# Expert-unit loops with the last turn peeled, its spans read before the loop and its token lists loaded into a separate buffer

A Trainium2 kernel in raw Bass, reviewed for correctness before it was run.

## The reference

~~~python
import math
import jax, jax.numpy as jnp
from jax import lax
import numpy as np
D_MODEL = 1024
BATCH = 1
SEQ = 1024
DEPTH = 1
EPS = 1e-6
MEM_LEN = 256
SSM_WIDTH = D_MODEL // 2
SSM_GROUP = 16
SSM_GROUPS = SSM_WIDTH // SSM_GROUP
SSM_STATE = 64
SGU_WIDTH = D_MODEL // 2
SGU_HEADS = 4
SGU_HEAD_DIM = SGU_WIDTH // SGU_HEADS
CHUNK = 128
XA_HEADS = 4
XA_HEAD_DIM = 128
XA_WIDTH = XA_HEADS * XA_HEAD_DIM
N_BRANCHES = 3
BRANCH_WIDTH = 512
IN_COLS = SSM_WIDTH + 2 * SGU_WIDTH + XA_WIDTH
N_GROUPS = 8
EXPERTS_PER_GROUP = 8
N_EXPERTS = N_GROUPS * EXPERTS_PER_GROUP
TOP_K = 2
D_FF_EXPERT = D_MODEL // 2
MOE_BLOCK = 128
kernel_name = "hybrid_s5_gmlp_memxattn_hmoe"
def rmsnorm(x, g):
    xf = x.astype(jnp.float32)
    y = xf * lax.rsqrt(jnp.mean(xf * xf, axis=-1, keepdims=True) + EPS)
    return (y * g.astype(jnp.float32)).astype(x.dtype)
def s5_ssm(u, lam_re, lam_im, log_dt, b_re, b_im, c_re, c_im, d_skip):
    f32 = jnp.float32
    bsz, s, _ = u.shape
    uf = u.astype(f32).reshape(bsz, s, SSM_GROUPS, SSM_GROUP)
    lam = lax.complex(lam_re.astype(f32), lam_im.astype(f32))
    dt = jnp.exp(log_dt.astype(f32))[:, None]
    lam_bar = jnp.exp(lam * dt)
    b = lax.complex(b_re.astype(f32), b_im.astype(f32))
    b_bar = ((lam_bar - 1.0) / lam)[..., None] * b
    bu = lax.complex(jnp.einsum('bsgh,gph->bsgp', uf, jnp.real(b_bar)),
                     jnp.einsum('bsgh,gph->bsgp', uf, jnp.imag(b_bar)))
    a = jnp.broadcast_to(lam_bar, bu.shape)
    def combine(left, right):
        a_l, x_l = left
        a_r, x_r = right
        return a_r * a_l, a_r * x_l + x_r
    _, states = lax.associative_scan(combine, (a, bu), axis=1)
    y = (jnp.einsum('bsgp,ghp->bsgh', jnp.real(states), c_re.astype(f32))
         - jnp.einsum('bsgp,ghp->bsgh', jnp.imag(states), c_im.astype(f32)))
    y = y + d_skip.astype(f32).reshape(SSM_GROUPS, SSM_GROUP) * uf
    return y.reshape(bsz, s, SSM_WIDTH).astype(u.dtype)
def spatial_gating(u, v, g_sgu, w_spatial, b_spatial):
    bsz, s, _ = v.shape
    v = rmsnorm(v, g_sgu)
    vc = v.reshape(bsz, s // CHUNK, CHUNK, SGU_HEADS, SGU_HEAD_DIM)
    mask = jnp.tril(jnp.ones((CHUNK, CHUNK), dtype=bool))
    w = jnp.where(mask, w_spatial, jnp.zeros_like(w_spatial))
    sv = jnp.einsum('hts,bcshd->bcthd', w, vc) + b_spatial.T[None, None, :, :, None]
    return u * sv.reshape(bsz, s, SGU_WIDTH)
def memory_cross_attention(q, mem_n, w_kv):
    bsz, s, _ = q.shape
    k, v = jnp.split(mem_n @ w_kv, 2, axis=-1)
    qh = q.reshape(bsz, s, XA_HEADS, XA_HEAD_DIM)
    kh = k.reshape(bsz, -1, XA_HEADS, XA_HEAD_DIM)
    vh = v.reshape(bsz, -1, XA_HEADS, XA_HEAD_DIM)
    scores = jnp.einsum('bshd,bmhd->bhsm', qh, kh).astype(jnp.float32) * (XA_HEAD_DIM ** -0.5)
    p = jax.nn.softmax(scores, axis=-1).astype(vh.dtype)
    o = jnp.einsum('bhsm,bmhd->bshd', p, vh)
    return o.reshape(bsz, s, XA_WIDTH)
def hybrid_mixer(h, mem, g_mix, g_mem, w_in, w_gate, b_gate, lam_re, lam_im, log_dt,
                 b_re, b_im, c_re, c_im, d_skip, w_glu, b_glu, g_sgu, w_spatial, b_spatial,
                 w_kv, w_branch, w_out):
    bsz, s, d = h.shape
    n = rmsnorm(h, g_mix)
    proj = n @ w_in
    x_ssm = proj[..., :SSM_WIDTH]
    uv = jax.nn.gelu(proj[..., SSM_WIDTH:SSM_WIDTH + 2 * SGU_WIDTH])
    q = proj[..., SSM_WIDTH + 2 * SGU_WIDTH:]
    y_s = jax.nn.gelu(s5_ssm(x_ssm, lam_re, lam_im, log_dt, b_re, b_im, c_re, c_im, d_skip))
    glu_a, glu_b = jnp.split(y_s @ w_glu + b_glu, 2, axis=-1)
    y_a = glu_a * jax.nn.sigmoid(glu_b)
    u, v = jnp.split(uv, 2, axis=-1)
    y_b = spatial_gating(u, v, g_sgu, w_spatial, b_spatial)
    y_c = memory_cross_attention(q, rmsnorm(mem, g_mem), w_kv)
    ys = jnp.stack([y_a, y_b, y_c], axis=2)
    br = jnp.einsum('bsic,icd->bsid', ys, w_branch)
    gates = jax.nn.sigmoid(n @ w_gate + b_gate).reshape(bsz, s, N_BRANCHES, d)
    merged = jnp.sum(gates * br, axis=2)
    return merged @ w_out
def hierarchical_moe(x, w_group, b_group, w_router, b_router, w1, w3, w2):
    bsz, s, d = x.shape
    t = bsz * s
    xf = x.reshape(t, d)
    group_logits = (xf @ w_group).astype(jnp.float32) + b_group.astype(jnp.float32)
    group_probs = jax.nn.softmax(group_logits, axis=-1)
    g_idx = jnp.argmax(group_logits, axis=-1)
    g_w = jnp.take_along_axis(group_probs, g_idx[:, None], axis=-1)[:, 0]
    all_logits = ((xf @ w_router).astype(jnp.float32) + b_router.astype(jnp.float32))
    all_logits = all_logits.reshape(t, N_GROUPS, EXPERTS_PER_GROUP)
    e_logits = jnp.take_along_axis(all_logits, g_idx[:, None, None], axis=1)[:, 0]
    top_vals, top_loc = lax.top_k(e_logits, TOP_K)
    e_w = jax.nn.softmax(top_vals, axis=-1)
    expert_ids = g_idx[:, None] * EXPERTS_PER_GROUP + top_loc
    weights = g_w[:, None] * e_w
    flat_e = expert_ids.reshape(-1)
    flat_tok = jnp.repeat(jnp.arange(t), TOP_K)
    flat_w = weights.reshape(-1)
    order = jnp.argsort(flat_e)
    sorted_e = flat_e[order]
    sorted_tok = flat_tok[order]
    sorted_w = flat_w[order]
    counts = jnp.bincount(flat_e, length=N_EXPERTS)
    padded = (counts + MOE_BLOCK - 1) // MOE_BLOCK * MOE_BLOCK
    start = jnp.cumsum(counts) - counts
    block_end = jnp.cumsum(padded)
    pstart = block_end - padded
    dest = pstart[sorted_e] + (jnp.arange(t * TOP_K) - start[sorted_e])
    n_blocks = -(-(t * TOP_K) // MOE_BLOCK) + N_EXPERTS
    buf = jnp.zeros((n_blocks * MOE_BLOCK, d), x.dtype).at[dest].set(xf[sorted_tok])
    block_expert = jnp.searchsorted(block_end, jnp.arange(n_blocks) * MOE_BLOCK, side='right')
    block_expert = jnp.minimum(block_expert, N_EXPERTS - 1)
    def expert_block(args):
        xb, e = args
        return (jax.nn.silu(xb @ w1[e]) * (xb @ w3[e])) @ w2[e]
    yb = lax.map(expert_block, (buf.reshape(n_blocks, MOE_BLOCK, d), block_expert))
    y_sorted = yb.reshape(-1, d)[dest] * sorted_w[:, None].astype(x.dtype)
    y = jnp.zeros((t, d), x.dtype).at[sorted_tok].add(y_sorted)
    return y.reshape(bsz, s, d)
def setup_inputs(seed: int = 0) -> dict:
    key = jax.random.key(seed)
    ks = iter(jax.random.split(key, 32))
    L = DEPTH
    f32 = jnp.float32
    def nrm(shape, scale):
        return jax.random.normal(next(ks), shape, f32) * scale
    def gain(shape):
        return 1.0 + nrm(shape, 0.01)
    x = nrm((BATCH, SEQ, D_MODEL), 1.0)
    mem = nrm((BATCH, MEM_LEN, D_MODEL), 1.0)
    g_mix = gain((L, D_MODEL))
    g_mem = gain((L, D_MODEL))
    w_in = nrm((L, D_MODEL, IN_COLS), D_MODEL ** -0.5)
    w_gate = nrm((L, D_MODEL, N_BRANCHES * D_MODEL), D_MODEL ** -0.5)
    b_gate = nrm((L, N_BRANCHES * D_MODEL), 0.01)
    lam_re = -0.5 + nrm((L, SSM_GROUPS, SSM_STATE), 0.01)
    lam_im = (jnp.pi * jnp.arange(SSM_STATE, dtype=f32))[None, None, :] + nrm((L, SSM_GROUPS, SSM_STATE), 0.01)
    log_dt = jax.random.uniform(next(ks), (L, SSM_GROUPS), f32, minval=math.log(1e-3), maxval=math.log(1e-1))
    b_re = nrm((L, SSM_GROUPS, SSM_STATE, SSM_GROUP), (2 * SSM_GROUP) ** -0.5)
    b_im = nrm((L, SSM_GROUPS, SSM_STATE, SSM_GROUP), (2 * SSM_GROUP) ** -0.5)
    c_re = nrm((L, SSM_GROUPS, SSM_GROUP, SSM_STATE), (2 * SSM_STATE) ** -0.5)
    c_im = nrm((L, SSM_GROUPS, SSM_GROUP, SSM_STATE), (2 * SSM_STATE) ** -0.5)
    d_skip = nrm((L, SSM_WIDTH), 1.0)
    w_glu = nrm((L, SSM_WIDTH, 2 * SSM_WIDTH), SSM_WIDTH ** -0.5)
    b_glu = nrm((L, 2 * SSM_WIDTH), 0.01)
    g_sgu = gain((L, SGU_WIDTH))
    w_spatial = nrm((L, SGU_HEADS, CHUNK, CHUNK), 0.5 * CHUNK ** -0.5)
    b_spatial = gain((L, SGU_HEADS, CHUNK))
    w_kv = nrm((L, D_MODEL, 2 * XA_WIDTH), D_MODEL ** -0.5)
    w_branch = nrm((L, N_BRANCHES, BRANCH_WIDTH, D_MODEL), BRANCH_WIDTH ** -0.5)
    w_out = nrm((L, D_MODEL, D_MODEL), D_MODEL ** -0.5)
    g_ffn = gain((L, D_MODEL))
    w_group = nrm((L, D_MODEL, N_GROUPS), D_MODEL ** -0.5)
    b_group = nrm((L, N_GROUPS), 0.01)
    w_router = nrm((L, D_MODEL, N_EXPERTS), D_MODEL ** -0.5)
    b_router = nrm((L, N_EXPERTS), 0.01)
    w1 = nrm((L, N_EXPERTS, D_MODEL, D_FF_EXPERT), D_MODEL ** -0.5)
    w3 = nrm((L, N_EXPERTS, D_MODEL, D_FF_EXPERT), D_MODEL ** -0.5)
    w2 = nrm((L, N_EXPERTS, D_FF_EXPERT, D_MODEL), D_FF_EXPERT ** -0.5)
    g_final = gain((D_MODEL,))
    return {"x": x, "mem": mem, "g_mix": g_mix, "g_mem": g_mem, "w_in": w_in,
            "w_gate": w_gate, "b_gate": b_gate, "lam_re": lam_re, "lam_im": lam_im,
            "log_dt": log_dt, "b_re": b_re, "b_im": b_im, "c_re": c_re, "c_im": c_im,
            "d_skip": d_skip, "w_glu": w_glu, "b_glu": b_glu, "g_sgu": g_sgu,
            "w_spatial": w_spatial, "b_spatial": b_spatial, "w_kv": w_kv,
            "w_branch": w_branch, "w_out": w_out, "g_ffn": g_ffn, "w_group": w_group,
            "b_group": b_group, "w_router": w_router, "b_router": b_router,
            "w1": w1, "w3": w3, "w2": w2, "g_final": g_final}
def reference(x, mem, g_mix, g_mem, w_in, w_gate, b_gate, lam_re, lam_im, log_dt, b_re, b_im,
              c_re, c_im, d_skip, w_glu, b_glu, g_sgu, w_spatial, b_spatial, w_kv, w_branch,
              w_out, g_ffn, w_group, b_group, w_router, b_router, w1, w3, w2, g_final):
    h = x
    for l in range(DEPTH):
        h = h + hybrid_mixer(h, mem, g_mix[l], g_mem[l], w_in[l], w_gate[l], b_gate[l],
                             lam_re[l], lam_im[l], log_dt[l], b_re[l], b_im[l], c_re[l],
                             c_im[l], d_skip[l], w_glu[l], b_glu[l], g_sgu[l], w_spatial[l],
                             b_spatial[l], w_kv[l], w_branch[l], w_out[l])
        h = h + hierarchical_moe(rmsnorm(h, g_ffn[l]), w_group[l], b_group[l], w_router[l],
                                 b_router[l], w1[l], w3[l], w2[l])
    return rmsnorm(h, g_final)
_drawn_inputs = setup_inputs
def setup_inputs(seed=0):
    import zlib
    import numpy as np
    out = dict(_drawn_inputs(seed))
    spreads = {}
    factors = {'g_mix': 7.347,
     'g_mem': 8.0,
     'b_gate': 8.0,
     'lam_re': 64.0,
     'lam_im': 15.854,
     'log_dt': 26.055,
     'b_re': 30.8,
     'b_im': 15.333,
     'c_re': 20.574,
     'c_im': 24.789,
     'b_glu': 21.645,
     'g_sgu': 8.0,
     'b_spatial': 7.808,
     'g_ffn': 5.304,
     'b_group': 4.051,
     'b_router': 21.876,
     'g_final': 33.547}
    for name, (base, spread) in spreads.items():
        noise = np.random.default_rng([zlib.crc32(name.encode()), seed]).standard_normal(out[name].shape)
        drawn = base * np.exp(spread * noise) if base else spread * noise
        out[name] = __import__('jax').numpy.asarray(drawn.astype(out[name].dtype))
    for name, factor in factors.items():
        out[name] = (out[name] * factor).astype(out[name].dtype)
    return out
~~~

## The kernel before

This version passed the check below.

Parts that the change does not touch are left out, as marked.

~~~python
from contextlib import ExitStack
import math
import concourse.bass as bass
from concourse import mybir
F32 = mybir.dt.float32
I32 = mybir.dt.int32
U32 = mybir.dt.uint32
ALU = mybir.AluOpType
ACT = mybir.ActivationFunctionType
AX = mybir.AxisListType
P = 128
D = 1024
KD = D // P
T = 1024
NT = T // P
HALF = 512
MEM = 256
NM = MEM // P
W = 512
KW = W // P
HEADS = 4
G = 32
GH = 16
NP_ = 64
PAIRS = G // 2
STEP = 8
CH = T // STEP
QUADS = 4
QP = PAIRS // QUADS
NG, PER = 8, 8
E = NG * PER
FF = 512
CAP = 32
QUARTERS = P // CAP
SLOTS = 4
TURNS = E // SLOTS
COLS = T // CAP
OUTS = 4
UNITS = E + 2 * T // CAP
SLOT_UNITS = TURNS + 2 * T // CAP
FIRST = 1000
LIGHT = 8
SPREAD_OVER = E - SLOTS - LIGHT
SPREAD = 47
ROUTES = E + NG
TILE_PAIRS = KD // 2
SETS = 3 * TILE_PAIRS
PRODUCTS = 7
BLENDS = 4 * SETS
EPS = 1e-6
N_SSM, N_BIAS = 12, 6
UP_INC = 16 * 2
ANG, SIN, COS = 14, 30, 32
ROUND = 1.5 * 2 ** 23
TURN_MID = 0.0019350051879882812
TURN_LOW = 2 * math.pi - 6.28125 - TURN_MID
QK_SCALE = 128 ** -0.5
# ... lines 58 to 62 left out
class Steps:
    def __init__(self, eng, sem):
        self.eng, self.sem, self.base, self.n = eng, sem, 0, 0
    def __call__(self, ins):
        ins.then_inc(self.sem, 1)
        self.n += 1
        self.eng.wait_ge(self.sem, self.base + self.n)
    def enter(self, i, per):
        self.kept = self.base + self.n
        self.base, self.n = self.kept + i * per, 0
# ... lines 73 to 75 left out
def program(nc, x, mem, g_mix, g_mem, w_in, w_gate, b_gate, lam_re, lam_im, log_dt, b_re, b_im,
# ... lines 77 to 79 left out
    with ctx:
        def sb(name, shape, dt=F32):
            return ctx.enter_context(nc.sbuf_tensor(name, shape, dt))
        def sem(name):
            return ctx.enter_context(nc.semaphore(name))
        act_bank = [ctx.enter_context(nc.psum_tensor(f"act_bank{i}", [P, 512], F32)) for i in range(4)]
        dve_bank = [ctx.enter_context(nc.psum_tensor(f"dve_bank{i}", [P, 512], F32)) for i in range(4)]
# ... lines 87 to 125 left out
        XC = mid_store[:, 0:4096].rearrange("c (g n) -> c g n", g=G)
# ... lines 127 to 129 left out
        YC = unit[5][:, :].rearrange("c (s z q g h) -> c z q s g h", s=STEP, z=2, q=QUADS, g=QP)
        YC_phase = unit[5][:, :].rearrange("c (s w) -> c s w", s=STEP)
        XC_skip = mid_store[:, 0:4096].rearrange("c (z q g s h) -> c z q g s h", z=2, q=QUADS, g=QP, s=STEP)
        CO = [unit[n][:, 0:PAIRS * 9 * GH].rearrange("p (j t h) -> p j t h", j=PAIRS, t=9) for n in (4, 9)]
# ... lines 134 to 149 left out
        KT = unit[10][0:GH, :].rearrange("h (g t) -> h g t", g=G)
        prep_tmp = unit[10][:, :]
        UT = [unit[10][:, 1024 * s:1024 * (s + 1)].rearrange("p (g c) -> p g c", g=2 * QP) for s in range(2)]
# ... lines 153 to 175 left out
        br_sums = [[home.rearrange("p (k c) -> p k c", k=2) for home in (
            unit[n][:, 3584:3840], unit[n][:, 3840:4096], lane_row[:, 256 * s:256 * (s + 1)])]
            for s, n in enumerate((8, 5))]
        gates = [b[:, HALF * n:HALF * (n + 1)] for b in rows_norm for n in range(2)]
        mixes = [rows_store[:, HALF * n:HALF * (n + 1)] for n in range(3)]
# ... lines 181 to 186 left out
        T4 = [unit[4][:, HALF * k:HALF * (k + 1)] for k in range(KW, KD)]
        Y1 = [gain_a[:, HALF * k:HALF * (k + 1)] for k in range(2)]
        Y2 = [gain_b[:, HALF * k:HALF * (k + 1)] for k in range(2)]
        Y4 = [rows_store[:, 3 * HALF:4 * HALF], spatialT[:, :, :].rearrange("p h t -> p (h t)")]
# ... lines 191 to 214 left out
        key_row, lighter = now[0:E, 348:348 + E], now[0:E, 412:412 + E]
        placed = lighter
        in_order = now[0:1, 0:5 * E].rearrange("p (n e) -> p n e", n=5)
        id_col, open_col, base_col, key_col, rank_col, turn_col, place_col, rev_col = (
            by_expert[:, n:n + 1] for n in range(8))
        of_expert = by_expert[:, 8:11]
        spread_col = by_expert[:, 11:12]
        spatial_raw = mid_store[:, 0:512].rearrange("t (h s) -> t h s", h=HEADS)
        square_x = [b[:, :] for b in rows_norm]
        square_dump = now
        w13 = [b[:, :].rearrange("p (w k n) -> p w k n", w=2, k=KD) for b in (norm_store, pair[5], mid_store, pair[8])]
        w2s = [b[:, :].rearrange("p (k n) -> p k n", k=4) for b in (unit[7], unit[10], unit[4], rows_store)]
        FQ, DQ = FF // QUARTERS, D // QUARTERS
        xg = gain_b[0:CAP, :]
        xT = gain_a[:, 0:256].rearrange("p (k t) -> p k t", k=KD)
        silu_g = gain_a[:, 256:384]
        hid = gain_a[:, 384:512]
        hidT = gain_a[:, 512:640].rearrange("p (j t) -> p j t", j=QUARTERS)
        y_rows = [lane_row[:, 0:DQ], lane_row[:, DQ:2 * DQ], now[:, 0:DQ], now[:, DQ:2 * DQ]]
        y_bank = [act_bank[1], act_bank[2], act_bank[3], dve_bank[2]]
        y_pick = [[b[:, D * (2 * n + c):D * (2 * n + c + 1)] for c in range(2)]
                  for b in (mid_store, pair[8]) for n in range(4)]
        mix_out = [pair[5][:, D * b:D * (b + 1)] for b in range(OUTS)]
        square_out = pair[5][:, D * OUTS:D * (OUTS + 1)]
        choice_diag = pair[5][:, D * OUTS + D:D * OUTS + 2 * D].rearrange("p (i c t) -> p i c t", i=NT // 2, c=2)
        sum_bank = [[bank[:, :] for bank in (act_bank + dve_bank)[2 * n:2 * n + 2]] for n in range(NT // 2)]
        half_square = meansq[:, NT:NT + 1]
        final_gain = unit[7][:, 0:D]
        xf_dram = nc.dram_tensor("xf_rows", [T, D], F32, kind="Internal").ap()
        h_dram = nc.dram_tensor("h_rows", [T, D], F32, kind="Internal").ap()
        table_dram = nc.dram_tensor("expert_token_table", [E * T, 1], I32, kind="Internal").ap()
        table_of = table_dram.rearrange("(e p n) a -> e p (n a)", e=E, p=CAP)
        y_dram = nc.dram_tensor("unit_results", [UNITS * CAP, D], F32, kind="Internal").ap()
        act_filled, act_drained = sem("act_filled"), sem("act_drained")
        dve_filled, dve_drained = sem("dve_filled"), sem("dve_drained")
        act_step, dve_step, pool_step = sem("act_step"), sem("dve_step"), sem("pool_step")
        consts_made, masks_made = sem("consts_made"), sem("masks_made")
# ... lines 252 to 267 left out
        weights_summed, terms_made, product_made = sem("weights_summed"), sem("terms_made"), sem("product_made")
        base_kept, gate_summed, gate_open = sem("base_kept"), sem("gate_summed"), sem("gate_open")
        br_weights_summed, br_terms_made, br_product_made = (
            sem("br_weights_summed"), sem("br_terms_made"), sem("br_product_made"))
        br_base_kept, br_summed = sem("br_base_kept"), sem("br_summed")
        powers_made, states_in_made = sem("powers_made"), sem("states_in_made")
        phase_seeded, phases_made = sem("phase_seeded"), sem("phases_made")
        sin_args, sin_made, tables_made, toep_made = (
            sem("sin_args"), sem("sin_made"), sem("tables_made"), sem("toep_made"))
        toep_cleared, results_cleared = sem("toep_cleared"), sem("results_cleared")
        skip_made, state_made, y_gelued = sem("skip_made"), sem("state_made"), sem("y_gelued")
        max_made, probs_made = sem("max_made"), sem("probs_made")
        v_normed, v_root, branch_b = sem("v_normed"), sem("v_root"), sem("branch_b")
        blended, xf_made, xf_stored = sem("blended"), sem("xf_made"), [sem(f"xf_stored{s}") for s in range(2)]
        table_cleared, routed, table_filled = sem("table_cleared"), sem("routed"), sem("table_filled")
        table_blank, tile_routed, rows_picked, weighted = (
            sem("table_blank"), sem("tile_routed"), sem("rows_picked"), sem("weighted"))
        tokens_loaded = [sem(f"tokens_loaded{s}") for s in range(SLOTS)]
        units_known, order_known = sem("units_known"), sem("order_known")
        group_max, group_sum, hot_made = sem("group_max"), sem("group_sum"), sem("hot_made")
        tokens_cleared = sem("tokens_cleared")
        up_loaded = [sem(f"up_loaded{s}") for s in range(SLOTS)]
        down_loaded = [sem(f"down_loaded{s}") for s in range(SLOTS)]
        per_slot = {n: [sem(f"{n}{s}") for s in range(SLOTS)] for n in
                    ("hid_ready", "hidT_ready", "y_ready", "y_drained", "y_stored")}
        gu_made, silu_made = sem("gu_made"), sem("silu_made")
        picked = [sem(f"picked{i}") for i in range(NT)]
        diag_made, half_summed, odd_summed, out_root = (
            sem("diag_made"), sem("half_summed"), sem("odd_summed"), sem("out_root"))
        out_made = [sem(f"out_made{z}") for z in range(2)]
        out_stored = [sem(f"out_stored{b}") for b in range(OUTS)]
        act_jobs, dve_jobs = {}, {}
        def plan(jobs, name, n):
            jobs[name] = sum(c for _, c in jobs.values()), n
        for family, rows in (
            (act_jobs, (("x0", 2), ("v0", 1), ("x2", 2), ("v1", 1), ("x4", 4), ("v2", 6), ("ssm_proj", STEP),
                        ("bin", 8), ("in0", 2), ("in1", 2), ("q0", 2), ("in2", 2), ("in3", 2), ("q2", 1), ("q3", 1),
# ... lines 305 to 318 left out
        def x_job(i):
            return job(act_jobs, f"x{0 if i < 2 else 2 if i < 4 else 4}", i - (0 if i < 2 else 2 if i < 4 else 4))
        def v_job(i):
            return job(act_jobs, f"v{i}") if i < 2 else job(act_jobs, "v2", i - 2)
        def q_job(n):
            return job(act_jobs, "q0", n) if n < 2 else job(act_jobs, f"q{n}") if n < 5 else job(act_jobs, "q5", n - 5)
        def glu_job(jobs, name, n):
            return job(jobs, name, n) if n < 6 else job(jobs, name + "6", n - 6)
        def score_job(i):
            return job(act_jobs, "scores", 3 * i - 3) if i else job(act_jobs, "s0")
        def u_job(i):
            return job(act_jobs, "scores", 3 * i + 2 if i < NT - 1 else 3 * i)
        def attend_job(i, n=0):
            return job(dve_jobs, "attend", 3 * i + (i >= 2) + max(0, i - 4) + n)
        def wT_job():
            return job(dve_jobs, "attend", 6)
        def mixing_job(i):
            return job(dve_jobs, "attend", 16 + 4 * i if i < 4 else 25 + i)
        def out_job(i):
            return job(dve_jobs, "out", 2 * i if i < 2 else 4 * i - 3)
        def logits_job(i):
            return job(dve_jobs, "out", 4 * i + 4 if i < NT - 1 else 4 * i + 1)
        def rank_job(i):
            return job(dve_jobs, "out", 4 * i + 7 if i < NT - 2 else 4 * NT - 2 + (i - NT + 2))
        br_bank = [dve_bank[(out_job(0) + b) % 4] for b in (2, 3, 1)]
        last_of = range(E - SLOTS, E)
        def in_sequence(c, shift):
            return nc.s_assert_within(c + shift, 0, UNITS - 1, skip_runtime_bounds_check_because=(
                "the units of all experts are at most UNITS"))
        def each_unit(eng, body, enter=None):
            with eng.Fori(0, TURNS) as t:
                for s in range(SLOTS):
                    at = bass.ds(t * SLOTS + s, 1)
                    first = eng.value_load(spans[0:1, 0, at], min_val=0, max_val=SLOT_UNITS)
                    end = eng.value_load(spans[0:1, 1, at], min_val=0, max_val=SLOT_UNITS)
                    shift = eng.value_load(spans[0:1, 2, at], min_val=0, max_val=2 * UNITS)
                    own = enter(s, t, first) if enter else first
                    with eng.Fori(first, end) as c:
                        body(c, s, in_sequence(c, shift), t, own)
        block = ctx.enter_context(nc.Block())
        @block.sync
        def _(sp):
            x_tiles = x[0].rearrange("(i p) d -> i p d", p=P)
            def columns(w, a, n):
                return w[:, a:a + n].rearrange("(k p) n -> p k n", p=P)
            for i in range(NT):
                if i == 4:
                    sp.dma_start(w_v, columns(w_in[0], 2 * W, W)).then_inc(w_loaded["v"], 16)
                sp.dma_start(x_rows[i], x_tiles[i]).then_inc(row_loaded[i], 16)
            for n, v in enumerate((lam_re, lam_im)):
                for g2 in range(2):
                    sp.dma_start(lam_raw[:, n, 64 * g2:64 * g2 + 64], v[0].rearrange("(g j) p -> g j p", g=2)[g2]
                                  ).then_inc(lam_loaded, 16)
            for g2 in range(2):
                sp.dma_start(lam_v[64 * g2:64 * g2 + 64, 2], bc(log_dt[0].rearrange("(g j) -> g j", g=2)[g2], 0, 64),
                              allow_slow_non_contiguous=True).then_inc(dt_loaded, 16)
            for n, v in enumerate((b_re, b_im)):
                for g2 in range(2):
                    sp.dma_start(B_in[n][64 * g2:64 * g2 + 64], v[0].rearrange("(g j) p h -> g p j h", g=2)[g2]
                                  ).then_inc(ssm_loaded, 16)
            for n, v in enumerate((c_re, c_im)):
                for z in range(2):
                    for g2 in range(2):
# ... lines 382 to 386 left out
            sp.dma_start(gate_bias[:, :, :], b_gate[0].rearrange("(i m p) -> p i m", i=3, p=P),
                          allow_slow_non_contiguous=True).then_inc(bias_loaded, 16)
            sp.dma_start(glu_bias[:, :], b_glu[0].rearrange("(m p) -> p m", p=P),
                          allow_slow_non_contiguous=True).then_inc(bias_loaded, 16)
            sp.dma_start(sgu_gain[:, :], g_sgu[0].rearrange("(m p) -> p m", p=P),
                          allow_slow_non_contiguous=True).then_inc(bias_loaded, 16)
            sp.dma_start(route_bias[:, 0:NG], bc(b_group[0], 0, P)).then_inc(bias_loaded, 16)
            sp.dma_start(route_bias[:, NG:], bc(b_router[0], 0, P)).then_inc(bias_loaded, 16)
# ... lines 395 to 445 left out
            def expert_down(w_down, s):
                sp.dma_start(w2s[s].rearrange("p k n -> p (k n)"), w_down.rearrange("e (p k) n -> p (e k n)", p=P)
                             ).then_inc(down_loaded[s], 16)
            def expert(at):
                return (w1[0][at], w3[0][at]), w2[0][at]
            sp.wait_ge(blended, BLENDS)
            for i in range(2):
# ... lines 453 to 458 left out
            for e in range(2):
                up, down = expert(bass.ds(e, 1))
                expert_up(up, e)
                expert_down(down, e)
# ... lines 463 to 465 left out
                    sp.dma_start(rows_in[i % 2][:, :], x_tiles[i]).then_inc(x_loaded[i % 2], 16)
            for i in range(6, NT):
                sp.wait_ge(h_stored[i % 2], 16 * (i // 2))
                sp.wait_ge(xf_made, i - 1)
                sp.dma_start(rows_in[i % 2][:, :], x_tiles[i]).then_inc(x_loaded[i % 2], 16)
            sp.wait_ge(dve_filled, out_job(NT - 1) + 2)
            up, down = expert(bass.ds(2, 1))
            expert_up(up, 2)
            expert_down(down, 2)
            up, down = expert(bass.ds(3, 1))
            expert_up(up, 3, halves=(0,))
            for s in range(2):
                sp.wait_ge(h_stored[s], 16 * (NT // 2))
                sp.wait_ge(xf_stored[s], 16 * (NT // 2))
            sp.wait_ge(act_filled, jobs_end(act_jobs, "xfT"))
            expert_down(down, 3)
            sp.wait_ge(rows_picked, 1)
            expert_up(up, 3, halves=(1,))
            def refill(e, s):
                first = sp.value_load(spans[0:1, 0, bass.ds(e, 1)], min_val=0, max_val=SLOT_UNITS)
                chosen_expert = sp.value_load(spans[0:1, 4, bass.ds(e, 1)], min_val=0, max_val=E - 1)
                up, down = expert(bass.ds(chosen_expert, 1))
                sp.wait_ge(per_slot["hid_ready"][s], first)
                sp.dma_start(tokens[:, s], table_of[bass.ds(chosen_expert, 1)].rearrange("e p n -> (e p) n")
                             ).then_inc(tokens_loaded[s], 16)
                expert_up(up, s)
                sp.wait_ge(per_slot["y_ready"][s], first)
                expert_down(down, s)
            with sp.Fori(1, TURNS) as t:
                for s in range(SLOTS):
                    refill(t * SLOTS + s, s)
            last = sp.value_load(spans[0:1, 1, E - SLOTS:E - SLOTS + 1], min_val=0, max_val=SLOT_UNITS)
            sp.wait_ge(per_slot["hid_ready"][0], last)
            for i in range(NT):
                sp.dma_start(h_late[:, i], h_dram[i * P:(i + 1) * P]).then_inc(row_loaded[i], 16)
            sp.wait_ge(per_slot["y_ready"][0], last)
            sp.dma_start(final_gain, bc(g_final, 0, P)).then_inc(gain_loaded["final"], 16)
            for i in range(NT):
                b = i % OUTS
                sp.wait_ge(out_made[i % 2], i // 2 + 1)
                sp.dma_start(out[0].rearrange("(i p) d -> i p d", p=P)[i], mix_out[b]).then_inc(out_stored[b], 16)
            for b in range(OUTS):
                sp.wait_ge(out_stored[b], 16 * NT // OUTS)
        @block.gpsimd
        def _(pool):
            step = Steps(pool, pool_step)
            step(nc.gpsimd.memset(ident[:, :], 0.0))
            nc.gpsimd.affine_select(out=ident[:, :], in_=ident[:, :], compare_op=ALU.not_equal, fill=1.0, base=0,
                                    pattern=[[-1, P]], channel_multiplier=1).then_inc(consts_made, 1)
# ... lines 515 to 517 left out
            nc.gpsimd.iota(token_id[:, :], [[P, NT]], base=0, channel_multiplier=1).then_inc(masks_made, 1)
            blank = now.bitcast(I32)
            nc.gpsimd.memset(no_token[:, :], T).then_inc(masks_made, 1)
            nc.gpsimd.memset(blank, T).then_inc(table_blank, 1)
# ... lines 522 to 532 left out
            for z in range(2):
                rows = (E + z * (UNITS - E) // 2) * CAP
                for n in range(2):
                    a = rows + n * 4 * P
# ... lines 537 to 619 left out
            pool.wait_ge(br_product_made, PRODUCTS * (SETS - 1) + 2)
            pool.dma_start(gain_a[:, :], bc(g_ffn[0], 0, P)).then_inc(gain_loaded["ffn"], 16)
            pool.wait_ge(br_product_made, PRODUCTS * SETS)
            step(nc.gpsimd.memset(ones, 1.0))
            nc.gpsimd.affine_select(out=lower, in_=ones, compare_op=ALU.is_gt, fill=0.0, base=0,
                                    pattern=[[1, P]], channel_multiplier=-1).then_inc(masks_made, 1)
            nc.gpsimd.iota(rev, [[-1, E]], base=FIRST, channel_multiplier=0,
                           allow_small_or_imprecise_dtypes=True).then_inc(masks_made, 1)
            nc.gpsimd.iota(id_col, [[0, 1]], base=0, channel_multiplier=1,
                           allow_small_or_imprecise_dtypes=True).then_inc(masks_made, 1)
            nc.gpsimd.memset(xg, 0.0).then_inc(tokens_cleared, 1)
            pool.wait_ge(table_cleared, 16)
            pool.wait_ge(masks_made, 2)
            pool.wait_ge(tokens_cleared, 1)
            pool.indirect_dma_start(xg, None, x[0], bass.IndirectOffsetOnAxis(ap=no_token[:, 0:1], axis=0),
                                    bounds_check=T - 1, oob_is_err=False).then_inc(tok_gathered, 16)
            for i in range(NT):
                pool.wait_ge(tile_routed, i + 1)
                for c in range(2):
                    pool.indirect_dma_start(
                        table_dram, bass.IndirectOffsetOnAxis(ap=table_row[:, c, i:i + 1], axis=0),
                        token_id[:, i:i + 1], None).then_inc(table_filled, 16)
            pool.wait_ge(routed, 1)
            def gather(idx, u):
                pool.wait_ge(tok_gathered, u * 16 + 16)
                pool.nop(nofuse=True)
                nc.gpsimd.tensor_copy(gather_idx[:, :], idx).then_inc(idx_copied, 1)
                pool.wait_ge(idx_copied, u + 1)
                pool.wait_ge(tok_turned, u + 1)
                pool.nop(nofuse=True)
                pool.indirect_dma_start(xg, None, xf_dram,
                                        bass.IndirectOffsetOnAxis(ap=gather_idx[:, 0:1], axis=0),
                                        bounds_check=T - 1, oob_is_err=False).then_inc(tok_gathered, 16)
            def unit_work(c, s, u, t, first):
                column = nc.s_assert_within(c - first, 0, COLS - 1, skip_runtime_bounds_check_because=(
                    "an expert has at most T tokens"))
                gather(tokens[:, s, bass.ds(column, 1)], u)
            def expert_tokens(s, t, first):
                pool.wait_ge(tokens_loaded[s], (t + 1) * 16)
                pool.nop(nofuse=True)
                return first
            each_unit(pool, unit_work, expert_tokens)
            units = (pool.value_load(spans[0:1, 1, E - 1:E], min_val=0, max_val=SLOT_UNITS)
                     + pool.value_load(spans[0:1, 2, E - 1:E], min_val=0, max_val=UNITS))
            gather(no_token[:, :], units)
            last = [pool.value_load(spans[0:1, 1, e:e + 1], min_val=0, max_val=SLOT_UNITS) for e in last_of]
            for s in range(SLOTS):
                pool.wait_ge(per_slot["y_stored"][s], last[s] * (16 * QUARTERS) + 16 * QUARTERS)
            pool.nop(nofuse=True)
            for i in range(NT):
                for c in range(2):
                    pool.indirect_dma_start(y_pick[i][c], None, y_dram,
                                            bass.IndirectOffsetOnAxis(ap=y_row[:, c, i:i + 1], axis=0)
                                            ).then_inc(picked[i], 16)
        @block.tensor
        def _(pe):
            def act_bank_for(n):
                if n >= 4:
                    pe.wait_ge(act_drained, n - 3)
                return act_bank[n % 4]
            def dve_bank_for(n):
                if n >= 4:
                    pe.wait_ge(dve_drained, n - 3)
                return dve_bank[n % 4]
            def accumulate(out_, pairs, first=True):
                for n, (stationary, moving) in enumerate(pairs):
                    ins = nc.tensor.matmul(out_, stationary, moving, start=first and n == 0,
                                           stop=n == len(pairs) - 1)
                return ins
            def turn(bank, blocks, rows=P):
                for n, block_ in enumerate(blocks):
                    ins = nc.tensor.transpose(bank[:, n * rows:(n + 1) * rows], block_, ident[0:rows, 0:rows])
                return ins
# ... lines 693 to 885 left out
            for i in range(4, NT):
                mixing(i)
            def product(bank, stationary, moving, first, signal):
                for k in range(len(moving)):
                    ins = nc.tensor.matmul(bank[:, :], stationary[k], moving[k], start=first and k == 0,
# ... lines 891 to 964 left out
            def rank(i):
# ... lines 966 to 970 left out
                if i == NT - 1:
                    for c in range(2):
                        nc.tensor.matmul(bank[:, 0:E], ones, hot[:, i - 1, c], start=False, stop=False)
                nc.tensor.matmul(bank[:, 0:E], ones, chosen, start=False, stop=True).then_inc(dve_filled, 1)
                if i == NT - 1:
                    bank = dve_bank_for(job(dve_jobs, "counts"))
# ... lines 977 to 1016 left out
            def turn_tokens(u):
                pe.wait_ge(tok_gathered, (u + 2) * 16)
                pe.nop(nofuse=True)
                turn(dve_bank[0], [xg[:, k * P:(k + 1) * P] for k in range(KD)], CAP).then_inc(tok_turned, 1)
            def work(c, s, u, t, first):
                pe.wait_ge(xT_ready, u + 1)
                pe.wait_ge(up_loaded[s], (t + 1) * UP_INC)
# ... lines 1024 to 1050 left out
        def _(act):
            step = Steps(act, act_step)
            act.dma_start(gain_a[:, :], bc(g_mix[0], 0, P)).then_inc(gains_loaded, 16)
            act.wait_ge(consts_made, 3)
            def drained(ins):
                ins.then_inc(act_drained, 1)
            def mean_root(src, dump, s, width=D):
                step(nc.scalar.activation(dump, src, ACT.Square, scale=width ** -0.5,
                                          accum_out=meansq[:, s:s + 1]))
                nc.scalar.activation(root[:, s:s + 1], meansq[:, s:s + 1], ACT.Sqrt, bias=consts[:, 0:1]
                                     ).then_inc(root_made[s], 1)
            def drain(name, i, dst, func=ACT.Copy, width=512, shape=None, bias=None):
                drain_job(job(act_jobs, name, i), dst, func, width, shape, bias)
            def drain_job(n, dst, func=ACT.Copy, width=512, shape=None, bias=None):
                act.wait_ge(act_filled, n + 1)
                src = act_bank[n % 4][:, 0:width]
# ... lines 1067 to 1223 left out
            act.wait_ge(table_filled, 16 * 2 * NT)
            for s in range(SLOTS):
                act.dma_start(tokens[:, s], table_of[s]).then_inc(tokens_loaded[s], 16)
            act.wait_ge(routed, 1)
            act.wait_ge(weighted, 1)
            step(nc.scalar.activation(table_mark[:, 0:1], consts[:, 0:1], ACT.Silu))
            for s in range(SLOTS):
                act.sem_inc(per_slot["y_drained"][s], 1)
                act.sem_inc(per_slot["y_stored"][s], 16 * QUARTERS)
            def gate(units):
                act.wait_ge(gu_made, units)
                nc.scalar.activation(silu_g, act_bank[0][:, 0:FQ], ACT.Silu).then_inc(silu_made, 1)
            def unit_work(c, s, u, t, row_shift):
                gate(u + 2)
                act.wait_ge(per_slot["y_ready"][s], c + 1)
                act.wait_ge(per_slot["y_stored"][s], c * (16 * QUARTERS) + 16 * QUARTERS)
                nc.scalar.activation(y_rows[s], y_bank[s][:, 0:DQ], ACT.Copy).then_inc(per_slot["y_drained"][s], 1)
                act.wait_ge(per_slot["y_drained"][s], c + 2)
                row = in_sequence(c, row_shift - UNITS)
                for z in range(QUARTERS):
                    act.dma_start(y_dram[bass.ds(row * CAP, CAP), z * DQ:(z + 1) * DQ],
                                  y_rows[s][z * CAP:(z + 1) * CAP]).then_inc(per_slot["y_stored"][s], 16)
            def result_rows(s, t, first):
                return act.value_load(spans[0:1, 3, bass.ds(t * SLOTS + s, 1)], min_val=0, max_val=2 * UNITS)
            gate(1)
            each_unit(act, unit_work, result_rows)
            for i in range(0, NT, 2):
                for z in range(2):
                    act.wait_ge(half_summed, i + z + 1)
                    step(nc.scalar.activation(square_out[:, z * HALF:(z + 1) * HALF], sum_bank[i // 2][z], ACT.Square,
                                              scale=D ** -0.5, accum_out=meansq[:, i:i + 1] if z else half_square))
                step(nc.scalar.activation(meansq[:, i:i + 1], meansq[:, i:i + 1], ACT.Identity, bias=half_square))
                act.wait_ge(odd_summed, i // 2 + 1)
                step(nc.scalar.activation(square_out, h_late[:, i + 1], ACT.Square, scale=D ** -0.5,
                                          accum_out=meansq[:, i + 1:i + 2]))
                nc.scalar.activation(root[:, i:i + 2], meansq[:, i:i + 2], ACT.Sqrt, bias=consts[:, 0:1]
                                     ).then_inc(out_root, 1)
        @block.vector
        def _(dve):
            v = nc.vector
            step = Steps(dve, dve_step)
            def inverse_root(a, b):
                at = slice(a, b)
                step(v.tensor_scalar(var[:, at], meansq[:, at], EPS, None, ALU.add))
                step(v.reciprocal(rstd[:, at], root[:, at]))
                step(v.tensor_tensor(var[:, at], var[:, at], rstd[:, at], ALU.mult))
                step(v.tensor_tensor(var[:, at], var[:, at], rstd[:, at], ALU.mult))
                step(v.tensor_scalar(var[:, at], var[:, at], -0.5, 1.5, ALU.mult, ALU.add))
                step(v.tensor_tensor(rstd[:, at], rstd[:, at], var[:, at], ALU.mult))
            def norm(dst, src, s, gain):
                return v.scalar_tensor_tensor(out=dst, in0=src, scalar=rstd[:, s:s + 1], in1=gain,
# ... lines 1275 to 1280 left out
            def x_norms(a, b):
                for i in range(a, b):
                    norm(x_rows[i], x_rows[i], i, gain_a[:, :]).then_inc(row_normed[i % 2], 1)
            def x_turned(a, b):
                for i in range(a, b):
# ... lines 1286 to 1300 left out
            def L(n, m=1):
                return lam_v[:, n] if m == 1 else lam_v[:, n:n + m]
            def tt(o, a, b, op):
                step(v.tensor_tensor(o, a, b, op))
            def ts(o, a, s1, op0, s2=None, op1=None):
                step(v.tensor_scalar(o, a, s1, s2, op0, op1) if op1 is not None else v.tensor_scalar(o, a, s1, None, op0))
            def mac(o, a, s, b, op0=ALU.mult, op1=ALU.add):
# ... lines 1308 to 1363 left out
            tt(L(45), L(45), L(43), ALU.mult)
            def complex_mul(o, a, b, tmp, conj_a=False):
                tt(tmp[0], a[0], b[0], ALU.mult)
                tt(tmp[1], a[1], b[1], ALU.mult)
# ... lines 1368 to 1489 left out
            def maxima(i):
                b = i % 2
                for n in range(2):
                    k = score_job(i) + n
                    dve.wait_ge(act_filled, k + 1)
                    step(v.tensor_reduce(soft[:, b, 2, 2 * n:2 * n + 2],
                                         act_bank[k % 4][:, :].rearrange("p (h m) -> p h m", h=2), AX.X, ALU.max))
                v.tensor_scalar(soft[:, b, 0], soft[:, b, 2], -QK_SCALE, None, ALU.mult).then_inc(max_made, 1)
                dve.wait_ge(max_made, i + 1)
            def probabilities(i):
# ... lines 1500 to 1599 left out
            def choose(i):
# ... lines 1601 to 1606 left out
                for c in range(2):
                    step(v.tensor_reduce(top[:, c:c + 1], masked, AX.X, ALU.max))
                    mac(trial, masked, top[:, c:c + 1], rev, ALU.is_ge, ALU.mult)
                    step(v.tensor_reduce(mark[:, c:c + 1], trial, AX.X, ALU.max))
                    v.tensor_scalar(hot[:, i, c], rev, mark[:, c:c + 1], None, ALU.is_equal).then_inc(hot_made, 1)
                    dve.wait_ge(hot_made, 2 * i + c + 1)
                    if c == 0:
# ... lines 1614 to 1624 left out
            def row_norm(i):
# ... lines 1626 to 1628 left out
                norm(rows_norm[s].rearrange("p (k q) -> p k q", k=KD), rows_in[s].rearrange("p (q k) -> p k q", k=KD),
                     s, gain_a[:, :].rearrange("p (q k) -> p k q", k=KD)).then_inc(xf_made, 1)
            residual(0)
            for i in range(NT):
# ... lines 1633 to 1658 left out
            mac(key_row, n_units[0:E, :], float(E), rev[0:E, :])
            v.memset(key_row[:, 0:SLOTS], 1e9).then_inc(units_known, 1)
            dve.wait_ge(units_known, 1)
            ts(lighter, key_row, key_col, ALU.is_lt)
# ... lines 1663 to 1672 left out
            drain("order", 0, lambda bank: v.tensor_copy(of_expert[:, 1:2], bank[0:E, 0:1]))
            v.tensor_scalar(placed, rev[0:E, :], place_col, None, ALU.is_equal).then_inc(order_known, 1)
            n_at, first_at, end_at, shift_at, row_at0 = (in_order[:, n] for n in range(5))
            n = job(dve_jobs, "order", 1)
# ... lines 1677 to 1686 left out
            ts(row_at0, row_at0, float(UNITS), ALU.add)
            v.tensor_copy(spans[0:1, 4], moved[:, 2]).then_inc(dve_drained, 1)
            dve.wait_ge(dve_drained, n + 1)
            v.tensor_copy(spans[0:1, 0:4], in_order[:, 1:5]).then_inc(routed, 1)
            dve.wait_ge(routed, 1)
            step(v.tensor_tensor_scan(all_ends, ones[:, 0:E], n_units, 0.0, ALU.mult, ALU.add))
# ... lines 1693 to 1704 left out
            def take_tokens(u):
                dve.wait_ge(tok_turned, u + 2)
                v.tensor_copy(xT, dve_bank[0][:, 0:KD * CAP].rearrange("p (k t) -> p k t", k=KD)
                              ).then_inc(xT_ready, 1)
            def unit_work(c, s, u, t, first):
                dve.wait_ge(silu_made, u + 1)
                v.tensor_tensor(hid, silu_g, act_bank[0][:, FQ:2 * FQ], ALU.mult).then_inc(per_slot["hid_ready"][s], 1)
# ... lines 1712 to 1741 left out
_INS = ["x", "mem", "g_mix", "g_mem", "w_in", "w_gate", "b_gate", "lam_re", "lam_im", "log_dt", "b_re", "b_im",
        "c_re", "c_im", "d_skip", "w_glu", "b_glu", "g_sgu", "w_spatial", "b_spatial", "w_kv", "w_branch",
        "w_out", "g_ffn", "w_group", "b_group", "w_router", "b_router", "w1", "w3", "w2", "g_final"]
def kernel(**inputs):
# ... lines 1746 to 1750 left out
    for name in _INS:
        a = np.ascontiguousarray(inputs[name])
        arrays[f"in_{name}"] = a
        args.append(nc.dram_tensor(f"in_{name}", a.shape, mybir.dt.from_np(a.dtype), kind="ExternalInput").ap())
    args.append(nc.dram_tensor("out_0", (1, T, D), F32, kind="ExternalOutput").ap())
# ... lines 1756 to 1758 left out
~~~

## The change

The last of the 16 turns over the expert slots is taken out of the runtime loop. The tensor, scalar and vector engines read its four spans into registers before the loop, so they do not pay for those loads near the end. Its four token lists go early into a spare part of `gain_a` under their own semaphore, so the last refills move weights only. GpSimd keeps reading its spans at the point of use and takes its lists from the new buffer.

~~~diff
--- before.py
+++ after.py
@@ -229,8 +229,9 @@
         xT = gain_a[:, 0:256].rearrange("p (k t) -> p k t", k=KD)
         silu_g = gain_a[:, 256:384]
         hid = gain_a[:, 384:512]
         hidT = gain_a[:, 512:640].rearrange("p (j t) -> p j t", j=QUARTERS)
+        last_tokens = gain_a[0:CAP, 640:640 + SLOTS * COLS].bitcast(I32).rearrange("t (s n) -> t s n", s=SLOTS)
         y_rows = [lane_row[:, 0:DQ], lane_row[:, DQ:2 * DQ], now[:, 0:DQ], now[:, DQ:2 * DQ]]
         y_bank = [act_bank[1], act_bank[2], act_bank[3], dve_bank[2]]
         y_pick = [[b[:, D * (2 * n + c):D * (2 * n + c + 1)] for c in range(2)]
                   for b in (mid_store, pair[8]) for n in range(4)]
@@ -282,8 +283,9 @@
         table_cleared, routed, table_filled = sem("table_cleared"), sem("routed"), sem("table_filled")
         table_blank, tile_routed, rows_picked, weighted = (
             sem("table_blank"), sem("tile_routed"), sem("rows_picked"), sem("weighted"))
         tokens_loaded = [sem(f"tokens_loaded{s}") for s in range(SLOTS)]
+        last_tokens_loaded = sem("last_tokens_loaded")
         units_known, order_known = sem("units_known"), sem("order_known")
         group_max, group_sum, hot_made = sem("group_max"), sem("group_sum"), sem("hot_made")
         tokens_cleared = sem("tokens_cleared")
         up_loaded = [sem(f"up_loaded{s}") for s in range(SLOTS)]
@@ -344,18 +346,33 @@
         last_of = range(E - SLOTS, E)
         def in_sequence(c, shift):
             return nc.s_assert_within(c + shift, 0, UNITS - 1, skip_runtime_bounds_check_because=(
                 "the units of all experts are at most UNITS"))
-        def each_unit(eng, body, enter=None):
-            with eng.Fori(0, TURNS) as t:
+        def span_of(eng, at):
+            return (eng.value_load(spans[0:1, 0, at], min_val=0, max_val=SLOT_UNITS),
+                    eng.value_load(spans[0:1, 1, at], min_val=0, max_val=SLOT_UNITS),
+                    eng.value_load(spans[0:1, 2, at], min_val=0, max_val=2 * UNITS))
+        def position(e):
+            return slice(e, e + 1)
+        def each_unit(eng, body, enter=None, ahead=True):
+            def units(s, t, span, own):
+                first, end, shift = span
+                with eng.Fori(first, end) as c:
+                    body(c, s, in_sequence(c, shift), t, own)
+            if ahead:
+                last_spans = [span_of(eng, position(e)) for e in last_of]
+                last_owns = [enter(s, TURNS - 1, position(e)) if enter else None for s, e in enumerate(last_of)]
+            with eng.Fori(0, TURNS - 1) as t:
                 for s in range(SLOTS):
                     at = bass.ds(t * SLOTS + s, 1)
-                    first = eng.value_load(spans[0:1, 0, at], min_val=0, max_val=SLOT_UNITS)
-                    end = eng.value_load(spans[0:1, 1, at], min_val=0, max_val=SLOT_UNITS)
-                    shift = eng.value_load(spans[0:1, 2, at], min_val=0, max_val=2 * UNITS)
-                    own = enter(s, t, first) if enter else first
-                    with eng.Fori(first, end) as c:
-                        body(c, s, in_sequence(c, shift), t, own)
+                    span = span_of(eng, at)
+                    units(s, t, span, enter(s, t, at) if enter else None)
+            for s, e in enumerate(last_of):
+                if ahead:
+                    units(s, TURNS - 1, last_spans[s], last_owns[s])
+                else:
+                    span = span_of(eng, position(e))
+                    units(s, TURNS - 1, span, enter(s, TURNS - 1, position(e)))
         block = ctx.enter_context(nc.Block())
         @block.sync
         def _(sp):
             x_tiles = x[0].rearrange("(i p) d -> i p d", p=P)
@@ -480,21 +497,28 @@
             sp.wait_ge(act_filled, jobs_end(act_jobs, "xfT"))
             expert_down(down, 3)
             sp.wait_ge(rows_picked, 1)
             expert_up(up, 3, halves=(1,))
-            def refill(e, s):
-                first = sp.value_load(spans[0:1, 0, bass.ds(e, 1)], min_val=0, max_val=SLOT_UNITS)
-                chosen_expert = sp.value_load(spans[0:1, 4, bass.ds(e, 1)], min_val=0, max_val=E - 1)
+            for s, e in enumerate(last_of):
+                last_expert = sp.value_load(spans[0:1, 4, position(e)], min_val=0, max_val=E - 1)
+                sp.dma_start(last_tokens[:, s], table_of[bass.ds(last_expert, 1)].rearrange("e p n -> (e p) n")
+                             ).then_inc(last_tokens_loaded, 16)
+            def refill(at, s, listed=True):
+                first = sp.value_load(spans[0:1, 0, at], min_val=0, max_val=SLOT_UNITS)
+                chosen_expert = sp.value_load(spans[0:1, 4, at], min_val=0, max_val=E - 1)
                 up, down = expert(bass.ds(chosen_expert, 1))
                 sp.wait_ge(per_slot["hid_ready"][s], first)
-                sp.dma_start(tokens[:, s], table_of[bass.ds(chosen_expert, 1)].rearrange("e p n -> (e p) n")
-                             ).then_inc(tokens_loaded[s], 16)
+                if listed:
+                    sp.dma_start(tokens[:, s], table_of[bass.ds(chosen_expert, 1)].rearrange("e p n -> (e p) n")
+                                 ).then_inc(tokens_loaded[s], 16)
                 expert_up(up, s)
                 sp.wait_ge(per_slot["y_ready"][s], first)
                 expert_down(down, s)
-            with sp.Fori(1, TURNS) as t:
+            with sp.Fori(1, TURNS - 1) as t:
                 for s in range(SLOTS):
-                    refill(t * SLOTS + s, s)
+                    refill(bass.ds(t * SLOTS + s, 1), s)
+            for s, e in enumerate(last_of):
+                refill(position(e), s, listed=False)
             last = sp.value_load(spans[0:1, 1, E - SLOTS:E - SLOTS + 1], min_val=0, max_val=SLOT_UNITS)
             sp.wait_ge(per_slot["hid_ready"][0], last)
             for i in range(NT):
                 sp.dma_start(h_late[:, i], h_dram[i * P:(i + 1) * P]).then_inc(row_loaded[i], 16)
@@ -649,17 +673,22 @@
                 pool.nop(nofuse=True)
                 pool.indirect_dma_start(xg, None, xf_dram,
                                         bass.IndirectOffsetOnAxis(ap=gather_idx[:, 0:1], axis=0),
                                         bounds_check=T - 1, oob_is_err=False).then_inc(tok_gathered, 16)
-            def unit_work(c, s, u, t, first):
+            def unit_work(c, s, u, t, own):
+                first, lists = own
                 column = nc.s_assert_within(c - first, 0, COLS - 1, skip_runtime_bounds_check_because=(
                     "an expert has at most T tokens"))
-                gather(tokens[:, s, bass.ds(column, 1)], u)
-            def expert_tokens(s, t, first):
-                pool.wait_ge(tokens_loaded[s], (t + 1) * 16)
+                gather(lists[:, s, bass.ds(column, 1)], u)
+            def expert_tokens(s, t, at):
+                first = pool.value_load(spans[0:1, 0, at], min_val=0, max_val=SLOT_UNITS)
+                if isinstance(t, int):
+                    pool.wait_ge(last_tokens_loaded, 16 * SLOTS)
+                else:
+                    pool.wait_ge(tokens_loaded[s], (t + 1) * 16)
                 pool.nop(nofuse=True)
-                return first
-            each_unit(pool, unit_work, expert_tokens)
+                return first, last_tokens if isinstance(t, int) else tokens
+            each_unit(pool, unit_work, expert_tokens, ahead=False)
             units = (pool.value_load(spans[0:1, 1, E - 1:E], min_val=0, max_val=SLOT_UNITS)
                      + pool.value_load(spans[0:1, 2, E - 1:E], min_val=0, max_val=UNITS))
             gather(no_token[:, :], units)
             last = [pool.value_load(spans[0:1, 1, e:e + 1], min_val=0, max_val=SLOT_UNITS) for e in last_of]
@@ -1242,10 +1271,10 @@
                 row = in_sequence(c, row_shift - UNITS)
                 for z in range(QUARTERS):
                     act.dma_start(y_dram[bass.ds(row * CAP, CAP), z * DQ:(z + 1) * DQ],
                                   y_rows[s][z * CAP:(z + 1) * CAP]).then_inc(per_slot["y_stored"][s], 16)
-            def result_rows(s, t, first):
-                return act.value_load(spans[0:1, 3, bass.ds(t * SLOTS + s, 1)], min_val=0, max_val=2 * UNITS)
+            def result_rows(s, t, at):
+                return act.value_load(spans[0:1, 3, at], min_val=0, max_val=2 * UNITS)
             gate(1)
             each_unit(act, unit_work, result_rows)
             for i in range(0, NT, 2):
                 for z in range(2):
~~~

## The check

The check is the build for the chip, then a run in the instruction-level simulator with its race detector on. The run must end, and the outputs must be finite and agree with the reference within bounds. The ways it can end:

A. it passes
B. a data race: two accesses to the same memory (SBUF, PSUM or DRAM) that nothing orders, a PSUM bank conflict among them
C. a semaphore race: a wait that different increments can meet, or an increment or clear that is not ordered with a wait and can change what the wait sees
D. deadlock or hang: instructions wait on each other for ever, whether the build finds the cycle, the simulator stops, or the run times out
E. NaN or inf turns up in an output or on the way
F. wrong values: finite, but they differ from the reference by more than the check allows
G. a read of memory that was never written or still holds another tile's data, or an access out of bounds
H. the build refuses the kernel: no space, an operand or instruction that the hardware rules do not allow, or a check of the builder such as low-precision accumulation
I. the chip stops the program with an error

## The review, before the run

**Turn counts.**
- `each_unit` runs `Fori(0, TURNS - 1)`, turns 0 to 14, and then a static turn 15.
- SP refills turns 1 to 14 in `Fori(1, TURNS - 1)` and turn 15 with `refill(position(e), s, listed=False)`.
- `up_loaded[s]` gets 1 + 14 + 1 = 16 steps of `UP_INC` = 32, which is 512. The tensor engine's wait at t = 15 is `(t + 1) * UP_INC` = 512, so it is met.
- `tokens_loaded[s]` gets ACT's first load plus 14 refills, 15 × 16 = 240. GpSimd's largest loop wait, at t = 14, is 240.
- `last_tokens_loaded` gets 4 × 16 = 64, and GpSimd waits for `16 * SLOTS` = 64. Only the full sum is awaited, so completion order among the four DMAs does not matter.

**Space of `last_tokens`.**
- It is `gain_a[0:32, 640:768]`, that is 4 × 32 int32. `xT`, `silu_g`, `hid` and `hidT` end at column 640, so nothing overlaps.
- The last earlier use of these bytes is the ffn gain in `row_norm`. That counts `xf_made`, the xf store follows it, and SP waits for all of `xf_stored` before the new DMA.
- The buffer is written once, so no refill can overwrite it.

**Spans read early.**
- Nothing shown rewrites `spans` after `routed`.
- SP reads row 4 after `rows_picked`. That appears to come from the vector engine after its `dve.wait_ge(routed, 1)`, as in the old refill.
- ACT waits for `routed` before its reads.
- GpSimd reloads `first` from the same position, so `column` is still 0 to 31.

**Arguments.** Without `enter`, `own` is now None where it was `first`. The tensor and vector bodies still name that parameter, but their shown lines use only c, s, u and t. A hidden use would fail the build. Twelve to sixteen long-lived registers per engine are a smaller build risk.

**Source of the early lists (least trust).** The new DMA reads `table_of[bass.ds(last_expert, 1)]` in DRAM.
- Its bytes are written by GpSimd's 16 indirect DMAs: `table_dram, bass.IndirectOffsetOnAxis(...)` with `.then_inc(table_filled, 16)`.
- The only shown wait for those is ACT's `act.wait_ge(table_filled, 16 * 2 * NT)`, for 256.
- The old SP read came after `sp.wait_ge(per_slot["hid_ready"][s], first)`. With at least one unit in the slot's first turn, `hid_ready` follows `silu_made`, which ACT counts after its `table_filled` wait. So the old read was ordered behind the scatter.
- The new read stands before that wait. SP has passed `h_stored`, `xf_stored`, `act_filled` and `rows_picked`, and none of these visibly follows `table_filled`.
- GpSimd issues a tile's scatters after `tile_routed`, and no shown line makes the vector engine wait for them to land. `rows_picked` therefore orders the index computation but not the DMA writes.
- The Trainium skill's page "DMA: Bandwidth & Descriptors" says DMAs are ordered only by waiting on the earlier one's completion semaphore. Here the issuers also differ, GpSimd and SP.
- About 2048 choices over 64 experts average 32 each, so the last four experts almost surely have entries. The read of all 1024 entries per expert then overlaps scattered writes.
- In time, the scatters probably finish during the sorting steps, so values may be right. A detector that follows semaphores would still see an unordered write and read of DRAM.
- A `table_filled` wait in unshown lines before `rows_picked` would close this. The direct remedy is `sp.wait_ge(table_filled, 16 * 2 * NT)` before the four loads.

**Hang.** No new cycle appears. The early loads wait for nothing inside the unit loops, and the refill order is unchanged.

**Numerics.** The arithmetic and the unit order are the same.

Chances: A 0.24, B 0.62, C 0.02, D 0.03, E 0.01, F 0.02, G 0.01, H 0.05, I 0.00.

Forecast: B.

## The result

The version failed with a data race.

~~~text
RaceCondition: Single-core race (core 0)
READ(expert_token_table) without proper synchronization with prior op WRITE(expert_token_table) that updates table_filled to 16, but this READ only waited on table_filled >= 0. Both are SDMA packets (numbered per (queue, engine) ring, over the whole run, in the order their producers registered them): prior is packet #10 on SWDGE queue 0 (qPoolDynamic) engine 6; current is packets on HWDGE queue of SP (qSPDynamicHW) engines 0,1,2,3,4,5,6,7,8,9,10,11,12,13,14,15 (#97 on engine 0): different DMA queues, and nothing but a waited semaphore orders packets across queues. Remedy: wait the earlier DMA' [cut]
Prior Instruction I-1144 :  PL DMACopy out=[dt.int32@expert_token_table_set:[[1, 65536], [1, 1]]] in=[dt.int32@token_id_set:[[8, 128], [1, 1]], dt.int32@table_row_set:[[16, 128], [1, 1]], R[Pool_last_index_1142]] queue=qPoolDynamic mode=Copy oob_is_err=True cce_op=AluOpType.bypass single_packet=False ant_dge_precooked=False  update:S[table_filled]+=16
Current Instruction I-219 :  SP DMACopy out=[dt.int32@gain_a_set+640:[[1024, 32], [1, 32]], R64[SP_bcreg0_lo:SP_bcreg0_hi]] in=[dt.int32@expert_token_table_set:R[SP_tmp_217][[32, 32], [1, 32]], R64[SP_bcreg0_lo:SP_bcreg0_hi]] queue=qSPDynamicHW mode=Copy oob_is_err=True cce_op=AluOpType.bypass single_packet=False ant_dge_precooked=True  update:S[last_tokens_loaded]+=16
~~~

## The repair

A later version passed the same check. Against the failing version:

~~~diff
--- before.py
+++ after.py
@@ -492,18 +492,19 @@
             up, down = expert(bass.ds(3, 1))
             expert_up(up, 3, halves=(0,))
             for s in range(2):
                 sp.wait_ge(h_stored[s], 16 * (NT // 2))
                 sp.wait_ge(xf_stored[s], 16 * (NT // 2))
             sp.wait_ge(act_filled, jobs_end(act_jobs, "xfT"))
             expert_down(down, 3)
             sp.wait_ge(rows_picked, 1)
             expert_up(up, 3, halves=(1,))
+            sp.wait_ge(table_filled, 16 * 2 * NT)
             for s, e in enumerate(last_of):
                 last_expert = sp.value_load(spans[0:1, 4, position(e)], min_val=0, max_val=E - 1)
                 sp.dma_start(last_tokens[:, s], table_of[bass.ds(last_expert, 1)].rearrange("e p n -> (e p) n")
                              ).then_inc(last_tokens_loaded, 16)
             def refill(at, s, listed=True):
                 first = sp.value_load(spans[0:1, 0, at], min_val=0, max_val=SLOT_UNITS)
                 chosen_expert = sp.value_load(spans[0:1, 4, at], min_val=0, max_val=E - 1)
                 up, down = expert(bass.ds(chosen_expert, 1))
                 sp.wait_ge(per_slot["hid_ready"][s], first)
~~~

## Why

**The fault.** The change moves a read of the DRAM expert-token table to a point on SP that nothing orders behind the scatters that fill the table.

These are GpSimd's scatters: `pool.indirect_dma_start(table_dram, bass.IndirectOffsetOnAxis(...), ...)`, each ending in `.then_inc(table_filled, 16)`. There are two for each of `NT` = 8 tiles, so 16 DMAs bring `table_filled` to 16 × 2 × 8 = 256.

The only wait for that total shown before the change is on ACT: `act.wait_ge(table_filled, 16 * 2 * NT)`.

**Why the old read was ordered.** In `refill`, SP first ran `sp.wait_ge(per_slot["hid_ready"][s], first)`. The vector engine raises `hid_ready` after `dve.wait_ge(silu_made, u + 1)`. ACT raises `silu_made` in `gate`, which it reaches after its `table_filled` wait. For `first` of at least 1, the read therefore stood behind all 16 scatters.

**Why the new read is not.** The four loads `sp.dma_start(last_tokens[:, s], table_of[bass.ds(last_expert, 1)]...)` come right after `sp.wait_ge(rows_picked, 1)` and `expert_up(up, 3, halves=(1,))`, before any `hid_ready` wait. The last waits shown on SP before them are `h_stored`, `xf_stored`, `act_filled` and `rows_picked`. A semaphore raised once the table row indices are computed does not say that the DMAs that use those indices have landed.

**How the message arises.** The prior write is the scatter that "updates table_filled to 16". That is the first increment, so the loop's first trip, i = 0 and c = 0; both its source and its index operand print without an offset. The current read writes `gain_a_set+640:[[1024, 32], [1, 32]]`, which is `last_tokens[:, 0]`, so s = 0.

The message says the read "only waited on table_filled >= 0". SP had therefore gained no ordering on that semaphore, directly or through another engine. This settles that no left-out line supplied the order. The two DMAs sit on `qPoolDynamic` and `qSPDynamicHW`, and the tool states that only a waited semaphore orders packets across queues.

**The repair.** One line is added: `sp.wait_ge(table_filled, 16 * 2 * NT)`, directly before the four loads. It waits for 256, the full sum, so every scatter has landed before SP issues the first load.

It is a cure and not a silencer, because it waits for completion on the engine that issues the dependent DMA. It closes no cycle: the scatters need only `tile_routed` and earlier waits, none of which these loads feed. The later version passed. The diff has no other change; the peeled loops, the early span reads, `last_tokens_loaded` and the space in `gain_a` stay as they were.

**Not settled.** The message reports missing order. It does not show that the read returned an old entry, and the output values of this version are not shown. Nor do the lines shown settle whether `first` can be 0 in the second turn, where the old wait would be met at once; the earlier version passed on the inputs used.

## On a chip

It could do harm: the skill page "DMA: Bandwidth & Descriptors" says that only the completion semaphore orders one DMA behind another, so a list could be loaded with an entry from before the scatter, and a token of a last-turn expert would then be left out of its unit. How likely that is cannot be told from what is shown, since each scatter can be issued once its tile is routed and may well have landed; not run on a chip.

## The review in hindsight

The review was right. The deciding step was to list who writes `table_of`, find that the only shown wait for `table_filled` is on ACT, and ask by what path the old SP read inherited that wait. It followed `hid_ready` back through `silu_made`, then saw that the new loads stand before `hid_ready`. It also separated `rows_picked`, which it read as ordering the index computation, from the completion of the DMAs that use the indices.

One supporting step is weak: "About 2048 choices over 64 experts average 32 each, so the last four experts almost surely have entries." The elements of `last_of` are positions in a computed order, not expert numbers. The code reads `spans[0:1, 4, position(e)]` to find which expert stands there, and an average does not settle the load at the end of that order. The scatter's printed destination is the whole table, `[[1, 65536], [1, 1]]`, and the message reports the read of the list at s = 0 as unordered against it.

## What to carry to other kernels

When a load is moved earlier, list every wait that stood before it in its old place, and follow each back to the producers it covered indirectly. Ordering that came through a chain over other engines is lost once the load passes the wait at the end of that chain, unless another wait supplies it. For a DMA that reads what another DMA wrote, look on the issuing engine for a wait, direct or through a chain, that covers the writer's full completion count; a semaphore raised when the writer's inputs were ready does not stand in for it.
